# A change to a kernel

A Trainium2 kernel in raw Bass. Each change is traced through the code before it is run; then its result is given, and at the end why.

## The inputs

From the reference program:

~~~python
D_MODEL = 1024
BATCH = 1
SEQ = 2048
DEPTH = 2
GRID_W = 64
CTX_LEN = 256
D_MIX = 1024
FOUR_GROUPS = 4
FOUR_DIM = 64
D_FOUR = FOUR_GROUPS * FOUR_DIM
NA_HEADS = 6
NA_HEAD_DIM = 64
D_NA = NA_HEADS * NA_HEAD_DIM
NA_KH = 8
NA_KW = 16
GLA_HEADS = 4
GLA_DK = 48
GLA_DV = 96
D_GLA_K = GLA_HEADS * GLA_DK
D_GLA_V = GLA_HEADS * GLA_DV
GLA_RANK = 16
GLA_TAU = 16.0
GLA_CHUNK = 64
ROPE_BASE = 10000.0
EPS = 1e-6
IN_SIZES = (D_FOUR, D_FOUR, D_NA, D_NA, D_NA, D_NA, D_GLA_K, D_GLA_K, D_GLA_V, D_GLA_V, GLA_RANK, GLA_RANK)
D_IN = sum(IN_SIZES)
IN_SPLITS = tuple(int(s) for s in np.cumsum(IN_SIZES)[:-1])
_first_inputs = first_inputs
_narrow_inputs = first_inputs
DEPTH_2 = 1
N_HEADS = 8
HEAD_DIM = 64
ATTN_WIDTH = N_HEADS * HEAD_DIM
DILATIONS = ((128, 1), (512, 4), (2048, 16))
BLK = 128
ROPE_THETA = 10000.0
GMLP_GROUPS = 4
GMLP_WIDTH = D_MODEL // 2
GMLP_GROUP_DIM = GMLP_WIDTH // GMLP_GROUPS
CHUNK = 128
IN_COLS = 4 * ATTN_WIDTH + 3 * GMLP_WIDTH
def setup_inputs(seed=0):
    out = dict(first_inputs(seed))
    for name, value in second_inputs(seed + 1).items():
        if name != "x":
            out[name + "_2"] = value
    return out
def setup_inputs(seed=0):
    import zlib
    import numpy as np
    out = dict(_drawn_inputs(seed))
    spreads = {}
    factors = {'ctx': 3.016,
     'q_norm_2': 8.0,
     'k_norm_2': 8.0,
     'ln_v_g_2': 5.587,
     'ln_v_b_2': 6.109,
     'b_spatial_2': 2.918,
     'g_ple_2': 2.861,
     'b_ple_gate_2': 2.991}
    for name, (base, spread) in spreads.items():
        noise = np.random.default_rng([zlib.crc32(name.encode()), seed]).standard_normal(out[name].shape)
        drawn = base * np.exp(spread * noise) if base else spread * noise
        out[name] = __import__('jax').numpy.asarray(drawn.astype(out[name].dtype))
    for name, factor in factors.items():
        out[name] = (out[name] * factor).astype(out[name].dtype)
    return out
~~~

## The kernel

This version passes the check below. Parts that the changes do not touch are left out, as marked.

~~~python
import math
import numpy as np
import concourse.bass as bass
from concourse import mybir
from contextlib import contextmanager
F32 = mybir.dt.float32
F32R = mybir.dt.float32r
I32 = mybir.dt.int32
ALU = mybir.AluOpType
ACT = mybir.ActivationFunctionType
AX = mybir.AxisListType
D = 1024
KC = D // 128
LX, LC = 2048, 256
LT = LX + LC
NT = LT // 128
NX = LX // 128
DEPTH = 2
EPS = 1e-6
D_FOUR, D_NA, D_GK, D_GV = 256, 384, 192, 384
NA_H, NA_D = 6, 64
GRID = 64
ROWS = LX // GRID
KH, KW = 8, 16
GH, GDK, GDV, RANK, CH = 4, 48, 96, 16, 64
# ... lines 26 to 34 left out
HIGHEST = 3e38
class Phase:
    def __init__(self, nc, name):
        self.nc, self.name = nc, name
    def sb(self, name, shape, dt=F32):
        return self.nc.alloc_sbuf_tensor(f"{self.name}_{name}", list(shape), dt)
    def ps(self, name, shape=(128, 512)):
        return self.nc.alloc_psum_tensor(f"{self.name}_{name}", list(shape), F32)
    def sem(self, name):
        return self.nc.alloc_semaphore(f"{self.name}_{name}")
class Split:
    def __init__(self, alloc, name, shape):
        self.hi, self.lo = alloc(f"{name}_hi", shape, F32R), alloc(f"{name}_lo", shape, F32R)
# ... lines 48 to 60 left out
class FirstTokens:
    def __init__(self, P, nc, area, src, eps, stored=None):
        self.nc, self.eps, self.stored = nc, eps, stored
        self.xb = [x.rearrange("p (t d) -> p t d", t=2) for x in (area[:, 0:2 * D], area[:, 2 * D:4 * D])]
        self.ss = P.sb("ss", [128, 2, 4])
        self.x_in = [P.sem(f"x_in{j}") for j in range(3)]
        self.ss_ok, self.xn_ok = P.sem("ss_ok"), P.sem("xn_ok")
        self.src = src
    def load(self, sp, h):
# ... lines 70 to 73 left out
        sp.dma_start(self.xb[h % 3], self.src(g).rearrange("(t p) d -> p t d", p=128)[:, t:t + 2, :]).then_inc(self.x_in[h % 3], 16)
    def squares(self, act, h, out):
# ... lines 76 to 79 left out
        act.activation(self.ss[:, h % 2, 2:4], self.ss[:, h % 2, 0:2], ACT.Sqrt, scale=1.0 / D, bias=self.eps[:, 0:1]).then_inc(self.ss_ok, 1)
    def norm(self, dve, h):
        nc, ss = self.nc, self.ss
# ... lines 83 to 140 left out
                    last = nc.tensor.transpose(tp[:, j * 128:(j + 1) * 128], arow[:, j * 128:(j + 1) * 128], keep["ident"][:, :])
# ... lines 142 to 172 left out
        self.bank = bank
        self.at = {n: r for r, n in enumerate(n for n, (c, a, b) in enumerate(blocks) if c in self.chunks and a < LX)}
# ... lines 175 to 202 left out
class Modulation:
    def __init__(self, P, nc, io, keep, area):
        self.nc, self.io, self.keep = nc, io, keep
# ... lines 206 to 217 left out
        self.sums = P.ps("msums", (128, 1024))
# ... lines 219 to 222 left out
    def pool(self, pool):
# ... lines 224 to 227 left out
        for j, (l, c0) in enumerate(self.chunks):
            if j < self.NG:
# ... lines 230 to 233 left out
                for r in range(2):
                    pool.dma_start(self.brow[r:r + 1, :], io["b_ada"][l:l + 1, c0:c0 + 512]).then_inc(self.b_in, 16)
            for k in range(KC):
# ... lines 237 to 239 left out
                pool.dma_start(self.w[i % 3][:, :], wv[l:l + 1, k, :, c0:c0 + 512].rearrange("a p n -> p (a n)")).then_inc(self.w_in[i % 3], 16)
# ... lines 241 to 257 left out
            nc.tensor.transpose(self.cols[:, 4 * KC:6 * KC], self.bt[:, :], self.keep["ident"][64:64 + 2 * KC, 64:64 + 2 * KC])
# ... lines 259 to 314 left out
class TokenTurn:
    def __init__(self, P, nc, io, hT, ident, scale, area, stored):
        self.stored = stored
        self.nc, self.io, self.hT, self.ident, self.scale = nc, io, hT, ident, scale
# ... lines 319 to 355 left out
        for kk in (0, 2):
# ... lines 357 to 371 left out
        for kk in (1, 3):
# ... lines 373 to 380 left out
        for kk in (1, 2, 3):
# ... lines 382 to 388 left out
    def done(self, eng):
        eng.wait_ge(self.tp_ok, 4 * self.NH)
        eng.wait_ge(self.lo_ok, 3 * self.NH)
def norm_project_cm(P, nc, tokens, hT, ident, scale_of, shift_of, normed, ahead, w, dst, ends, area, rotation, mod=None):
# ... lines 393 to 413 left out
    with nc.Block() as block:
        @block.sync
        def _(sp):
# ... lines 417 to 431 left out
            def store(n):
                c, a, b = blocks[n]
                if n in rotation.at:
                    sp.wait_ge(rotation.rot_ok, rotation.at[n] + 1)
                else:
                    sp.wait_ge(ev_act if n % 2 else ev_dve, n // 2 + 1)
                sp.dma_start(dst(c, a, b), zo[n % 4][:, 0:b - a]).then_inc(z_out[n % 4], 16)
            for n, (c, a, b) in enumerate(blocks):
# ... lines 440 to 445 left out
                elif n == first[c] and c + 1 == NC:
                    sp.wait_ge(rotation.rot_ok, len(rotation.at))
# ... lines 448 to 523 left out
        def _(dve):
            def split(c):
# ... lines 526 to 530 left out
                nc.vector.tensor_tensor(wb[c % 2].lo[:, :, :], raw[c % 2][:, :, :], wb[c % 2].hi[:, :, :].bitcast(F32), ALU.subtract).then_inc(w_ok, 1)
# ... lines 532 to 600 left out
class FirstChunk:
# ... lines 602 to 604 left out
        self.src, self.width = src, width
    def load(self, sp):
        sp.dma_start(self.raw[:, :, 0:self.width], self.src).then_inc(self.w_in, 16)
# ... lines 608 to 612 left out
        self.bank = [P.ps(f"dbank{j}") for j in range(4)]
        (self.c_in, self.z_in, self.g_mm, self.g_ev, self.ln_ok, self.b_ok, self.b_out) = [P.sem(n) for n in (
            "dc_in", "dz_in", "dg_mm", "dg_ev", "dln_ok", "db_ok", "db_out")]
        self.at = {sum(tiles[:c]) + 3 * j + 1: 5 * c + j for c in range(4) for j in range(5)}
# ... lines 617 to 675 left out
def project_tm(P, nc, hT, first, w, dst, widths, funcs, tiles, heads=None, spatial=None, decays=None, turn=None):
    n_chunks, width = len(funcs), max(widths)
    at = [sum(tiles[:c]) for c in range(n_chunks + 1)]
# ... lines 679 to 687 left out
    with nc.Block() as block:
        @block.sync
        def _(sp):
# ... lines 691 to 701 left out
            for c in range(n_chunks):
# ... lines 703 to 707 left out
                for t in range(tiles[c]):
# ... lines 709 to 719 left out
                    sp.dma_start(dst(c, t), zo[n % 3][:, 0:widths[c]]).then_inc(z_out[n % 3], 16)
# ... lines 721 to 762 left out
        def _(dve):
            def split(c):
                dve.wait_ge(w_in, 16 * (c + 1))
                for k in range(KC):
# ... lines 767 to 771 left out
                    if k % 2 == 0:
                        nc.vector.tensor_tensor(wb.lo[:, k, s], raw[:, k, s], wb.hi[:, k, s].bitcast(F32), ALU.subtract).then_inc(lo_dve, 1)
# ... lines 774 to 793 left out
        def _(pool):
            def split(c):
                for k in range(1, KC, 2):
                    pool.wait_ge(hi_ok, KC * c + k + 1)
                    s = slice(0, widths[c])
                    nc.gpsimd.tensor_tensor(wb.lo[:, k, s], raw[:, k, s], wb.hi[:, k, s].bitcast(F32), ALU.subtract).then_inc(lo_pool, 1)
# ... lines 800 to 812 left out
        def _(act):
            if turn:
                turn.act(act, 0)
            for c in range(n_chunks):
                for t in range(tiles[c]):
# ... lines 818 to 829 left out
                    if decays and n in decays.at:
                        decays.act(act, decays.at[n])
                    if spatial and c == n_chunks - 1:
                        spatial.act(act, t)
QR, QC = 8, 16
PADR = 98
class KeyWindow:
    def __init__(self, r0, c0):
        self.r0, self.c0 = r0, c0
        rows = range(min(max(r0 - KH // 2, 0), ROWS - KH), min(max(r0 + QR - 1 - KH // 2, 0), ROWS - KH) + KH)
        self.m0 = min(max(c0 - KW // 2, 0), GRID - 24)
        self.nc = 31 if 0 < c0 < GRID - QC else 24
        inner = 0 < r0 < ROWS - QR
        self.k0, self.nr = rows[0], len(rows)
        self.step = 5 if inner and self.nc == 24 else 4
        if inner:
            self.nr = -(-self.nr // self.step) * self.step
        self.parts = [min(self.step, self.nr - x) for x in range(0, self.nr, self.step)]
        self.width = self.nr * self.nc
        self.kind = (0 if r0 == 0 else 1 if inner else 2, 0 if c0 == 0 else 2 if c0 == GRID - QC else 1)
    def chunks(self):
        return [(self.k0 + self.step * j, n, n * self.nc) for j, n in enumerate(self.parts)]
    def query_rows(self, rows):
        return rows[0:LX].rearrange("(r c) d -> r c d", c=GRID)[self.r0:self.r0 + QR, self.c0:self.c0 + QC, :]
def key_windows():
    all_ = [KeyWindow(r, c) for r in range(0, ROWS, QR) for c in range(0, GRID, QC)]
    seq = [(1, 1), (1, 0), (1, 2), (0, 1), (2, 1), (0, 0), (0, 2), (2, 0), (2, 2)]
    return seq, sorted(all_, key=lambda w: seq.index(w.kind))
class Neighbourhood:
    def __init__(self, P, last):
        self.last = last
# ... lines 861 to 868 stand in the diff
            "q_in", "k_in", "pad_ok", "pad_in", "pad_out", "near_in", "zero_ok")]
        self.lines_in, self.mask_ok, self.table_ok = P.sem("lines_in"), P.sem("mask_ok"), P.sem("table_ok")
    def load_bias(self, eng, l, io):
        eng.wait_ge(self.pad_ok, 1)
        eng.dma_start(self.pad[4:94, 8:39], io["rpb"][l:l + 1, :, :, :].rearrange("a h r c -> (a h r) c")).then_inc(self.pad_in, 16)
        eng.wait_ge(self.pad_in, 16)
        base = io["rpb_pad"][0, 0, 0:1]
        copies = bass.AP(base.tensor, base.offset, [[QC * 48, PADR], [48, QC], [1, 48]])
        eng.dma_start(copies, self.pad[:, None, :].to_broadcast([PADR, QC, 48])).then_inc(self.pad_out, 16)
    def load_lines(self, eng, io):
        for x in range(3):
            r0, c0 = (0, QR, ROWS - QR)[x], (0, QC, GRID - QC)[x]
            rows, cols = io["col_mask"][2 * r0:2 * r0 + 1, :], io["col_mask"][c0:c0 + 1, :]
            eng.dma_start(self.lines[:, 0, x, :], bass.AP(rows.tensor, rows.offset, [[2 * GRID, QR], [0, QC], [1, GRID]])).then_inc(self.lines_in, 16)
            eng.dma_start(self.lines[:, 1, x, :], bass.AP(cols.tensor, cols.offset, [[0, QR], [GRID, QC], [1, GRID]])).then_inc(self.lines_in, 16)
    def load_tokens(self, eng, io):
        eng.dma_start(self.q[:, :, :], io["zcm"][2:5, :, 0:LX if self.last else LT].rearrange("c p t -> p c t")).then_inc(self.q_in, 16)
        eng.dma_start(self.kk[:, :, :], io["zcm"][5:8, :, :].rearrange("c p t -> p c t")).then_inc(self.k_in, 16)
    def load_near(self, eng, io, r):
        if r == 0:
            eng.wait_ge(self.pad_out, 16)
        base = io["rpb_pad"][0, 0, 0:1]
        for h in range(NA_H):
            at = base.offset + (7 - r + 15 * h) * QC * 48 + 15
            src = bass.AP(base.tensor, at, [[47, QC], [QC * 48, 16], [1, 32]])
# ... lines 894 to 899 stand in the diff
        r0, c0 = (0, QR, ROWS - QR)[w.kind[0]], (0, QC, GRID - QC)[w.kind[1]]
        k0, m0 = w.k0 - w.r0 + r0, w.m0 - w.c0 + c0
        rows, cols = self.lines[:, 0, w.kind[0], 2 * k0:2 * (k0 + w.nr):2], self.lines[:, 1, w.kind[1], m0:m0 + w.nc]
        if y >= 2:
            eng.wait_ge(self.table_ok, y)
        eng.tensor_tensor(grid(self.mask[:, 0:w.width]), rows[:, :, None].to_broadcast([128, w.nr, w.nc]),
                          cols[:, None, :].to_broadcast([128, w.nr, w.nc]), ALU.add).then_inc(self.mask_ok, 1)
# ... lines 907 to 913 stand in the diff
        nc.vector.memset(self.table[0][:, :, 512:512 + LC], 0.0)
        dve.wait_ge(self.lines_in, 16 * 6)
        dve.wait_ge(self.near_in, 16 * NA_H * QR)
        self.build(dve, 0)
def fourier_phase(nc, l, io, keep, na):
    with phase(nc, f"four{l}") as P:
        dch = P.sb("dch", [128, 2, 2, 256])
        wf = P.sb("wf", [128, 2, 256])
        w2 = P.sb("w2", [128, 2, 512])
        fx = P.sb("fx", [128, 2, LT])
# ... lines 924 to 929 left out
        acc = [P.ps(f"acc{b}") for b in range(6)]
        fx_in, w_in, d1_in, d2_in, w2_mm, w2_ok, ab_mm, ab_dve, ab_act, y_mm, y_ev, o_mm, o_ev = [P.sem(s) for s in (
            "fx_in", "w_in", "d1_in", "d2_in", "w2_mm", "w2_ok", "ab_mm", "ab_dve", "ab_act", "y_mm", "y_ev",
            "o_mm", "o_ev")]
# ... lines 934 to 936 left out
        NAB = N2 if na.last else N2 + 2
        LF = LX if na.last else LT
        yrows = io["four_y"].rearrange("(p t) c -> p t c", t=N2)
        NO = 16 if na.last else 16 + 2
        with nc.Block() as block:
            @block.sync
            def _(sp):
# ... lines 944 to 949 left out
                na.load_bias(sp, l, io)
                na.load_lines(sp, io)
                na.load_tokens(sp, io)
                for t in range(N2):
                    sp.wait_ge(y_ev, t + 1)
                    sp.dma_start(yrows[:, t, :], yo[t % 4][:, :]).then_inc(y_out[t % 4], 16)
                    if t < QR:
                        na.load_near(sp, io, t)
                for j in range(4):
                    sp.wait_ge(y_out[j], 16 * (N2 // 4))
                sp.wait_ge(y_mm, N2)
                for j in range(4):
                    sp.dma_start(ab[:, 4 * j:4 * j + 4, :],
                                 io["four_y"][j * 512:(j + 1) * 512, :].rearrange("(a p) c -> p a c", p=128)).then_inc(yi_in[j], 16)
# ... lines 964 to 969 stand in the diff
                        dst = io["mix"][0:LX, 0:256].rearrange("(a b c) d -> b a c d", a=16, b=16)[n, :, :, :]
                        pool.dma_start(dst, fo[n % 3][:, :]).then_inc(o_out[n % 3], 16)
                    else:
                        pool.dma_start(io["mix"][LX + (n - 16) * 128:LX + (n - 15) * 128, 0:256],
                                       fo[n % 3][:, :]).then_inc(o_out[n % 3], 16)
                for j in range(3):
                    pool.wait_ge(o_out[j], 16 * ((NO + 2 - j) // 3))
            @block.tensor
            def _(pe):
                pe.wait_ge(w_in, 32)
# ... lines 980 to 987 left out
                for t in range(NAB):
                    if t >= 2:
                        pe.wait_ge(ab_act if t % 2 else ab_dve, t // 2)
                    for k in range(2):
                        lhs = fx[:, k, t:LX:N2] if t < N2 else fx[:, k, LX + (t - N2) * 128:LX + (t - N2 + 1) * 128]
# ... lines 993 to 1006 left out
                for n in range(NO):
                    if n >= 2:
                        pe.wait_ge(o_ev, n - 1)
# ... lines 1010 to 1022 left out
            def _(dve):
# ... lines 1024 to 1029 left out
                na.bias(nc, dve)
                for n in range(NO):
# ... lines 1032 to 1034 left out
                    nc.vector.tensor_copy(fo[n % 3][:, :], acc[n % 2][:, 0:256]).then_inc(o_ev, 1)
            @block.scalar
            def _(act):
                for t in range(1, NAB, 2):
                    act.wait_ge(ab_mm, t + 1)
                    act.activation(ab[:, t, :], acc[3][:, :], ACT.Copy).then_inc(ab_act, 1)
                for t in range(N2):
                    act.wait_ge(y_mm, t + 1)
                    if t >= 4:
                        act.wait_ge(y_out[t % 4], 16 * (t // 4))
                    act.activation(yo[t % 4][:, :], acc[4 + t % 2][:, :], ACT.Copy).then_inc(y_ev, 1)
def neighbourhood_phase(nc, l, io, keep, na, pre):
# ... lines 1047 to 1065 stand in the diff
        o_out = [P.sem(f"o_out{j}") for j in range(2)]
        v_in = [P.sem(f"v_in{j}") for j in range(2)]
        windows = na.windows
        NWIN = len(windows)
        tiles = windows + [None] * (0 if na.last else LC // 128)
        units = [(i, h) for i in range(len(tiles)) for h in range(NA_H)]
        NU = len(units)
        NP = NU // 2
        first = 4 * NA_H
        kind_of = [na.kinds.index(w.kind) for w in windows]
        first_tile = [kind_of.index(y) for y in range(len(na.kinds))]
# ... lines 1077 to 1089 stand in the diff
                def load_v(i):
                    w = windows[i]
                    if i >= 2:
                        sp.wait_ge(pv_mm, NPT * (i - 1))
                    for j, (r, n, nk) in enumerate(w.chunks()):
                        src = io["ztm"][0:LX, 1024:1024 + D_NA].rearrange("(r c) d -> r c d", c=GRID)[r:r + n, w.m0:w.m0 + w.nc, :]
                        sp.dma_start(v[i % 2][0:nk, j, :], src).then_inc(v_in[i % 2], 16)
                load_v(0)
                sp.dma_start(vc[:, :, :], io["ztm"][LX:LT, 1024:1024 + D_NA].rearrange("(t p) c -> p t c", p=128)).then_inc(vc_in, 16)
                load_v(1)
# ... lines 1100 to 1131 stand in the diff
                            if y >= 2:
                                pool.wait_ge(m_ok, NA_H * i)
                            na.build(pool, y)
            @block.tensor
            def _(pe):
                def score_pair(p):
                    i, c = units[2 * p][0], units[2 * p][1] // 2
                    w = tiles[i]
                    if p >= 1:
                        pe.wait_ge(m_ok, 2 * p)
                    if c == 0:
                        pe.wait_ge(qt_ok, i + 1)
                    for h in range(2):
# ... lines 1145 to 1164 stand in the diff
                    for bk, j, nk, c0 in ks:
                        if bk == 1:
                            last = nc.tensor.transpose(tpb[0:nk, j * 128:(j + 1) * 128], s_sb[n % 3][:, c0:c0 + nk], keep["ident"][:, :])
                    last.then_inc(tb_mm, 1)
                def values(p):
                    i, c = units[2 * p][0], p % NPT
                    pe.wait_ge(ta_ev, 2 * p + 2)
                    pe.wait_ge(tb_ev, 2 * p + 2)
                    if p >= 1:
# ... lines 1174 to 1180 stand in the diff
                            last = nc.tensor.matmul(otp[64 * h:64 * h + 64, 0:128],
                                                    vs[0:nk, j, (2 * c + h) * 64:(2 * c + h + 1) * 64], pt[p % 2][0:nk, h, 4 * bk + j, :],
                                                    start=(m == 0), stop=(m == len(ks) - 1), skip_group_check=True)
                    last.then_inc(pv_mm, 1)
                def back(p):
                    i, c = units[2 * p][0], p % NPT
                    pe.wait_ge(ot_ev, p + 1)
                    if c == 0 and i >= 1:
                        pe.wait_ge(o_ev, i)
                    nc.tensor.transpose(ops[:, c * 128:(c + 1) * 128], ot[p % 2][:, :], keep["ident"][:, :]).then_inc(back_mm, 1)
                pe.wait_ge(na.k_in, 16)
                score_pair(0)
                for p in range(NP + 2):
# ... lines 1194 to 1199 left out
                    if p < NP:
                        transposes(2 * p + 1)
                    if p == 1:
                        pe.wait_ge(vc_in, 16)
                    if 1 <= p <= NP:
                        values(p - 1)
            @block.vector
            def _(dve):
                def softmax_max(n):
                    i, h = units[n]
                    wl = width(i)
# ... lines 1211 to 1227 stand in the diff
                    if n >= 4:
                        dve.wait_ge(pv_mm, n // 2 - 1)
# ... lines 1230 to 1236 stand in the diff
                    dve.wait_ge(back_mm, NPT * (i + 1))
                    dve.wait_ge(e_ok, NA_H * (i + 1))
                    if i >= 2:
                        dve.wait_ge(o_out[i % 2], 16 * (i // 2))
                    nc.vector.reciprocal(rd[:, i % 2, :], st[:, i % 2, :, 3])
                    dve.drain()
                    nc.vector.tensor_tensor(o[i % 2][:, :].rearrange("p (h d) -> p h d", d=64),
                                            ops[:, 0:D_NA].rearrange("p (h d) -> p h d", d=64),
                                            rd[:, i % 2, :, None].to_broadcast([128, NA_H, 64]), ALU.mult).then_inc(o_ev, 1)
                nc.vector.memset(pre.ls[:, :], math.log(GDK ** -0.5)).then_inc(pre.ls_ok, 1)
                softmax_max(0)
                softmax_max(1)
                for n in range(NU + 4):
# ... lines 1250 to 1255 left out
                    if n >= NA_H and (n - 4) % NA_H == NA_H - 1:
                        out((n - 4) // NA_H)
            @block.scalar
            def _(act):
                def exps(n):
                    i, h = units[n]
                    w = width(i) + LC
                    act.wait_ge(m_ok, n + 1)
                    if h == 0 and i >= 2:
                        act.wait_ge(o_ev, i - 1)
                    m = st[:, i % 2, h, :]
                    act.activation(s_sb[n % 3][:, 0:w], s_sb[n % 3][:, 0:w], ACT.Exp, scale=-1.0, bias=m[:, 1:2],
                                   accum_out=m[:, 3:4]).then_inc(e_ok, 1)
                def values_out(p):
                    act.wait_ge(pv_mm, p + 1)
                    if p >= 2:
                        act.wait_ge(back_mm, p - 1)
                    act.activation(ot[p % 2][:, :], otp[:, 0:128], ACT.Copy).then_inc(ot_ev, 1)
                exps(0)
                for n in range(NU):
# ... lines 1276 to 1281 left out
                    act.wait_ge(tb_mm, n + 1)
                    if n >= 4:
                        act.wait_ge(pv_mm, n // 2 - 1)
                    act.activation(pt[n // 2 % 2][:, n % 2, 4:6, :], tpb[:, 0:256].rearrange("p (a b) -> p a b", b=128), ACT.Copy).then_inc(tb_ev, 1)
                values_out(NP - 1)
def gla_phase(nc, l, io, keep, wo, pre):
# ... lines 1288 to 1293 left out
    with phase(nc, f"gla{l}") as P:
# ... lines 1295 to 1303 left out
        S = P.sb("S", [128, 2, NCH, GDV])
        at = P.sb("at", [128, 2, 2, CH])
        asum = [P.sb(f"asum{j}", [128, 2, CH]) for j in range(2)]
        o = [P.sb(f"o{j}", [128, 2 * GDV]) for j in range(2)]
        bank = [P.ps(f"bank{n}") for n in range(8)]
# ... lines 1309 to 1316 left out
        tiles = linear_tiles(l)
# ... lines 1318 to 1323 left out
        q_in, k_in, v_in = P.sem("q_in"), P.sem("k_in"), P.sem("v_in")
# ... lines 1325 to 1327 left out
        with nc.Block() as block:
            @block.sync
            def _(sp):
# ... lines 1331 to 1337 left out
                sp.dma_start(q[:, 0:LQ], io["zcm"][9, :, 0:LQ]).then_inc(q_in, 16)
# ... lines 1339 to 1456 left out
            def _(dve):
# ... lines 1458 to 1466 left out
                def queries_decayed(d):
                    dve.wait_ge(m["exp_q"], d + 1)
                    dve.wait_ge(q_in, 16)
# ... lines 1470 to 1486 left out
                def masked(g):
# ... lines 1488 to 1494 left out
                    nc.vector.tensor_tensor(asum[g % 2][:, :, :], at[:, :, 0, :], at[:, :, 1, :], ALU.add).then_inc(m["a_ok"], 1)
# ... lines 1496 to 1604 left out
def linear_tiles(l):
    tiles = [n for j in range(NX // 2) for n in (NX // 2 - 1 - j, NX // 2 + j)]
# ... lines 1607 to 1610 left out
class OutputWeights:
# ... lines 1612 to 1618 left out
        self.lo = [self.lo_rows[k // 2][:, (k % 2) * D:(k % 2 + 1) * D] for k in range(KC)]
# ... lines 1620 to 1640 left out
    def low(self, nc, pool, j):
        k, c = j // 2, slice(512 * (j % 2), 512 * (j % 2 + 1))
        pool.wait_ge(self.hi_ok, k + 1)
        nc.gpsimd.tensor_tensor(self.lo[k][:, c], self.raw[k][:, c], self.hi[:, k, c].bitcast(F32), ALU.subtract).then_inc(self.lo_ok, 1)
def normed_rows(io, t):
    return io["z2"][t * 128:(t + 1) * 128, D:2 * D] if t < NX else io["z2"][(t - NX) * 128:(t - NX + 1) * 128, 2 * D:3 * D]
class TokenStores:
# ... lines 1648 to 1652 left out
        self.last = nc.alloc_semaphore(f"tok{l}_last")
    def normed(self, eng, tile):
        t = self.seq.index(tile)
        if t == self.n - 1:
            eng.wait_ge(self.last, 16)
        else:
            eng.wait_ge(self.xno[t % 2], 16 * (t // 2 + 1))
    def residuals(self, eng):
        for j, sem in enumerate(self.xo):
            eng.wait_ge(sem, 16 * ((self.n + len(self.xo) - 1 - j) // len(self.xo)))
def out_phase(nc, l, io, keep, wo, stored):
# ... lines 1664 to 1670 left out
    with phase(nc, f"out{l}") as P:
# ... lines 1672 to 1679 left out
        ss = P.sb("ss", [128, 2, 2, GH])
# ... lines 1681 to 1690 left out
        gate_in, ss_ok, sr_ok, m_ok, t_mm, t_dve, t_act, y_mm, y_ok, x_ok = [P.sem(s) for s in (
# ... lines 1692 to 1695 left out
        with nc.Block() as block:
            @block.sync
            def _(sp):
                for t in range(NO):
                    rows = slice(seq[t] * 128, (seq[t] + 1) * 128)
                    if t >= 2:
                        sp.wait_ge(m_ok, t - 1)
# ... lines 1703 to 1729 left out
            def _(dve):
                def mixed(t):
# ... lines 1732 to 1736 left out
                    nc.vector.tensor_reduce(ss[:, j, 0, :], sq[:, :, :], AX.X, ALU.add).then_inc(ss_ok, 1)
# ... lines 1738 to 1747 left out
                    nc.vector.tensor_tensor(g, g, sq[:, :, :], ALU.mult).then_inc(m_ok, 1)
                def taken(t):
# ... lines 1750 to 1753 left out
                    for i in range(2):
                        if i:
                            dve.wait_ge(t_act, t + 1)
                        src = tp[j][i][:, :].rearrange("p (a b) -> p a b", b=128)
# ... lines 1758 to 1806 left out
            def _(act):
                def root(t):
                    act.wait_ge(ss_ok, t + 1)
                    act.activation(ss[:, t % 2, 1, :], ss[:, t % 2, 0, :], ACT.Sqrt, scale=1.0 / GDV, bias=keep["eps"][:, 0:1]).then_inc(sr_ok, 1)
# ... lines 1811 to 1853 left out
            def _(pe):
                def transposes(t):
                    pe.wait_ge(m_ok, t + 1)
# ... lines 1857 to 1876 left out
class HeadNormRope:
    def __init__(self, P, nc, io, keep, area):
        self.nc, self.io, self.keep = nc, io, keep
# ... lines 1880 to 1889 left out
        self.ss = P.sb("ss", [128, 2, 2, HB])
# ... lines 1891 to 1893 left out
    def load(self, sp):
        io = self.io
        for dst, src in ((self.pos_i[:, :], io["positions"]), (self.inv[:, :], bcast_rows(io["inv_freq"], 32)),
                         (self.wqk[:, 0, :], bcast_rows(io["q_norm"], HD)), (self.wqk[:, 1, :], bcast_rows(io["k_norm"], HD))):
            sp.dma_start(dst, src).then_inc(self.cst_in, 16)
# ... lines 1899 to 1946 left out
    def dve(self, dve, u, bank, out, bank_read, stored, stores):
# ... lines 1948 to 1955 left out
        nc.vector.tensor_reduce(self.ss[:, j, 0, :], self.sq[j][:, :, :], AX.X, ALU.add).then_inc(self.ss_ok, 1)
# ... lines 1957 to 1986 left out
        self.nc, self.io, self.keep = nc, io, keep
# ... lines 1988 to 2017 left out
class FinalWeights:
# ... lines 2019 to 2029 left out
    def stored(self, eng, t):
        eng.wait_ge(self.sto[t % 3], 16 * (t // 3 + 1))
# ... lines 2032 to 2038 left out
        self.ss = P.sb("hss", [128, 2, NX])
    def load_gate(self, sp, io, k):
        src = io["w_ple_gate"][k * 128:(k + 1) * 128, :] if k < KC else io["w_ple_proj"][(k - KC) * 128:(k - KC + 1) * 128, :]
        sp.dma_start(self.rows[:, k, :], src).then_inc(self.rows_in[k], 16)
    def split(self, nc, pool, raw, k):
# ... lines 2044 to 2046 left out
        nc.gpsimd.tensor_tensor(self.wo.lo[:, k, :], raw[k % 2][:, :], self.wo.hi[:, k, :].bitcast(F32), ALU.subtract).then_inc(self.lo_ok, 1)
def branch_phase(nc, io, keep, fw):
# ... lines 2049 to 2057 left out
    with phase(nc, "br") as P:
# ... lines 2059 to 2065 left out
        s_sb = [P.sb(f"s{j}", [128, 2, 2, 256]) for j in range(2)]
# ... lines 2067 to 2069 left out
        S = [[P.ps(f"S{h}{j}") for j in range(2)] for h in range(2)]
        T = [P.ps(f"T{a}") for a in range(2)]
        O, OT = P.ps("O"), P.ps("OT")
        (band_in, s_mm, m_ok, e_ok, x_mm, x_ev, pv_mm, ot_ev, back_mm, o_ev) = [P.sem(n) for n in (
            "band_in", "s_mm", "m_ok", "e_ok", "x_mm", "x_ev", "pv_mm", "ot_ev", "back_mm", "o_ev")]
# ... lines 2075 to 2088 left out
        def queries(h, p, n):
            _, r, c, b = blocks[n]
            return qT[64 * h:64 * h + 64, p, c + r * 128 * b:c + r * (128 * (b + 1) - 1) + 1:r]
# ... lines 2092 to 2095 left out
        with nc.Block() as block:
            @block.sync
            def _(sp):
# ... lines 2099 to 2103 left out
                def load_v(n):
                    if n >= 5:
                        sp.wait_ge(pv_mm, 2 * (n - 3))
                    sp.dma_start(vp[n % 5][:, :], value_rows(n)).then_inc(lv[n % 5], 16)
# ... lines 2108 to 2183 left out
                        last = nc.tensor.transpose(O[:, c:c + 128], ot[s % 2][:, a, :], keep["ident"][:, :])
# ... lines 2185 to 2208 left out
            def _(dve):
                def maxima(s):
# ... lines 2211 to 2214 left out
                    c0 = 128 * halves(n)[0]
                    for a in range(2):
                        if s >= 2:
                            dve.wait_ge(t_mm[a], s - 1)
                        for h in range(2):
                            c = 512 + 4 * (s % 2) + 2 * a + h
                            last = nc.vector.tensor_tensor_reduce(out=s_sb[s % 2][:, a, h, c0:256], in0=S[h][s % 2][:, 256 * a + c0:256 * a + 256],
                                                                  in1=band[:, blocks[n][0], c0:256], scale=-1.0, scalar=HIGHEST, op0=ALU.add, op1=ALU.min,
                                                                  accum_out=o[n % 3][:, c:c + 1])
                    last.then_inc(m_ok, 1)
                def take(s, a):
# ... lines 2226 to 2228 left out
                    src = T[a][:, :].rearrange("p (a b) -> p a b", b=128)
# ... lines 2230 to 2245 left out
            def _(act):
                def taken(u):
                    t = u // 2
                    act.wait_ge(x_mm, u + 1)
                    if u % 2:
                        dst, src = kT[:, :, :, 8 * t:8 * t + 8], T[1][:, :].rearrange("p (a m c) -> p a c m", m=8, c=16)
                    else:
                        dst, src = qT[:, :, t * 128:(t + 1) * 128], T[1][:, :].rearrange("p (a b) -> p a b", b=128)
                    act.activation(dst, src, ACT.Copy).then_inc(x_ev, 1)
                def exps(s):
                    n = s // 2
                    act.wait_ge(m_ok, s + 1)
                    c0 = 128 * halves(n)[0]
# ... lines 2259 to 2283 left out
def mixed_phase(nc, io, keep, fw):
    with phase(nc, "mo") as P:
# ... lines 2286 to 2296 left out
        TD, TE, SG = P.ps("TD"), P.ps("TE"), P.ps("SG")
# ... lines 2298 to 2304 left out
        with nc.Block() as block:
# ... lines 2306 to 2361 left out
                    last = nc.tensor.transpose(TD[:, g * 128:(g + 1) * 128], ws[:, g, :], keep["ident"][:, :])
# ... lines 2363 to 2374 left out
            def _(dve):
# ... lines 2376 to 2413 left out
                def take(t):
# ... lines 2415 to 2417 left out
                    src = TD[:, :].rearrange("p (a b) -> p a b", b=128)
# ... lines 2419 to 2471 left out
def last_phase(nc, io, keep, fw):
    with phase(nc, "fin") as P:
# ... lines 2474 to 2481 left out
        wl = P.sb("wl", [128, 4, D], F32R)
        accG = [P.ps(f"accG{i}") for i in range(2)]
        accP = [P.ps(f"accP{i}") for i in range(2)]
        TD, TE, TP = P.ps("TD"), P.ps("TE"), P.ps("TP")
        hi = lambda k: fw.wo.hi[:, k, :] if k < KC else fw.wo.lo[:, k - KC, :]
        lo = lambda k: fw.wo.lo[:, k + 2, :] if k < KC - 2 else wl[:, k - KC + 2, :]
# ... lines 2488 to 2495 left out
        with nc.Block() as block:
# ... lines 2497 to 2528 left out
                        last = nc.tensor.transpose(TP[:, k * 128:(k + 1) * 128], pl[t % 2][:, k * 128:(k + 1) * 128], keep["ident"][:, :])
# ... lines 2530 to 2558 left out
            def _(dve):
# ... lines 2560 to 2565 left out
                def take(t):
# ... lines 2567 to 2571 left out
                    hi, lo = hT[t % 2].hi, hT[t % 2].lo
# ... lines 2573 to 2661 left out
def first_layer(nc, l, io, keep, before, stored):
    last = l == DEPTH - 1
    xin = (lambda g: io["x"] if g < 4 else io["ctx"]) if l == 0 else (lambda g: io["z2"][0:LX, D:2 * D] if g < 4 else io["z2"][0:LC, 2 * D:3 * D])
    with phase(nc, f"tw{l}") as W:
# ... lines 2666 to 2670 left out
        with nc.cleanup_on_exit():
# ... lines 2672 to 2681 left out
            with phase(nc, f"tm{l}") as P:
                tiles = [NX if last else NT] * 2 + [NT] * 2
# ... lines 2684 to 2686 left out
    with phase(nc, f"pre{l}") as Q:
        pre = LinearInputs(Q, nc)
        with phase(nc, f"nain{l}") as P:
            na = Neighbourhood(P, last)
# ... lines 2691 to 2697 left out
def program(nc, io):
    keep = {
        "ident": nc.alloc_sbuf_tensor("ident", [128, 128], F32),
        "eps": nc.alloc_sbuf_tensor("eps", [128, 1], F32),
        "cs": nc.alloc_sbuf_tensor("cs", [128, KC, 2], F32),
        "shift": nc.alloc_sbuf_tensor("shift", [128, KC, 2], F32),
        "scale": nc.alloc_sbuf_tensor("scale", [128, KC, 2], F32),
        "g_in": nc.alloc_sbuf_tensor("g_in", [128, KC], F32),
# ... lines 2706 to 2721 left out
        before, stored = stored, TokenStores(nc, l, 7 if l == DEPTH - 1 else 5)
        first_layer(nc, l, io, keep, before, stored)
    second_block(nc, io, keep, stored)
def laid_out(a):
    f = lambda n: np.ascontiguousarray(a[n])
    sizes = (256, 256, 384, 384, 384, 384, 192, 192, 384, 384, 16, 16)
    at = np.cumsum((0,) + sizes)
    w = f("w_in")
    fx, fg, nq, nk, nv, ng, gq, gk, gv, gg, zf, zb = (w[:, :, at[i]:at[i + 1]] for i in range(12))
# ... lines 2731 to 2767 left out
def shape_tables():
# ... lines 2769 to 2803 left out
    same = (s_ // CH) == (t_ // CH)
    t["gla_mask"] = np.stack([same & (s_ <= t_), same & (s_ >= t_)], 1).astype(np.int32)
    cq = np.arange(GRID)
    st = np.clip(cq - KW // 2, 0, GRID - KW)
# ... lines 2808 to 2831 left out
~~~

## The check

Each version is built for the chip and then run in the instruction-level simulator with its race detector on. The run must end, and the outputs must be finite and agree with the reference within bounds. A version can fail by a data race, a semaphore race, a deadlock, NaN or inf, wrong values, a read of memory that it has not written, or a refusal by the build. The simulator fills memory that was never written with NaN and refuses most reads of bytes that still belong to an earlier tile. The race detector takes semaphore waits and drains, with what follows from them, as order. Queue order serves between TensorE's matmuls and transposes, except in the row-tile case below; on another engine it does not order a compute instruction's write after an earlier compute instruction's read, whatever the distance. It also counts as data races, when nothing orders them, two engines on one PSUM bank and 32-partition quadrant, reads included; two matmuls from different row tiles of one tiling mode into one bank and quadrant; and two Pool instructions in which different Q7 cores both read or both write the same 16 partitions, the cores being counted from each operand's start partition. A wait on an engine's compute instruction covers its earlier compute instructions. Most reads of SBUF or PSUM bytes last written under another tensor's name are refused, padding included.

## Change 1, to the kernel above

~~~diff
--- before.py
+++ after.py
@@ -861,8 +861,9 @@
         self.kinds, self.windows = key_windows()
         self.q = P.sb("q", [128, 3, LX if last else LT])
         self.kk = P.sb("k", [128, 3, LT])
+        self.qt, self.qt_ok = [P.sb(f"qt{j}", [128, NA_H // 2, 128]) for j in range(3)], P.sem("qt_ok")
         self.near = P.sb("near", [128, NA_H, 16, 32])
-        self.table = [P.sb("tab0", [128, NA_H, 512 + LC])]
+        self.table = [P.sb("tab0", [128, NA_H // 2, 1024 + LC])]
         self.lines, self.mask = P.sb("lines", [128, 2, 3, GRID]), P.sb("mask", [128, 496])
         self.pad = P.sb("pad", [PADR, 48])
         self.q_in, self.k_in, self.pad_ok, self.pad_in, self.pad_out, self.near_in, self.zero_ok = [P.sem(s) for s in (
@@ -894,6 +895,15 @@
             eng.dma_start(self.near[QC * r:QC * (r + 1), h, :, :], src).then_inc(self.near_in, 16)
     def clear(self, nc, pool):
         nc.gpsimd.memset(self.pad[:, :], 0.0).then_inc(self.pad_ok, 1)
+    def queries(self, nc, i):
+        if i < len(self.windows):
+            w = self.windows[i]
+            src = self.q[:, :, 0:LX].rearrange("p x (r c) -> p x r c", c=GRID)[:, :, w.r0:w.r0 + QR, w.c0:w.c0 + QC]
+            dst = self.qt[i % 3][:, :, :].rearrange("p x (r c) -> p x r c", c=QC)
+        else:
+            at = LX + 128 * (i - len(self.windows))
+            src, dst = self.q[:, :, at:at + 128], self.qt[i % 3][:, :, :]
+        nc.gpsimd.tensor_scalar(dst, src, NA_D ** -0.5, None, ALU.mult).then_inc(self.qt_ok, 1)
     def build(self, eng, y):
         w = next(w for w in self.windows if w.kind == self.kinds[y])
         grid = lambda x: x.rearrange("p (r c) -> p r c", c=w.nc)
@@ -907,7 +917,8 @@
         eng.wait_ge(self.mask_ok, y + 1)
         a, b = w.k0 - w.r0 + 4, w.m0 - w.c0 + 8
         for h in range(NA_H):
-            last = eng.tensor_tensor(grid(self.table[y % 2][:, h, 512 - w.width:512]), self.near[:, h, a:a + w.nr, b:b + w.nc],
+            at = 512 + LC if h % 2 else 512 - w.width
+            last = eng.tensor_tensor(grid(self.table[y % 2][:, h // 2, at:at + w.width]), self.near[:, h, a:a + w.nr, b:b + w.nc],
                                      grid(self.mask[:, 0:w.width]), ALU.add)
         last.then_inc(self.table_ok, 1)
     def bias(self, nc, dve):
@@ -964,6 +975,9 @@
             @block.gpsimd
             def _(pool):
                 na.clear(nc, pool)
+                pool.wait_ge(na.q_in, 16)
+                for i in range(3):
+                    na.queries(nc, i)
                 for n in range(NO):
                     pool.wait_ge(o_ev, n + 1)
                     if n < 16:
@@ -1047,19 +1061,18 @@
     with phase(nc, f"na{l}") as P:
         q, kk = na.q, na.kk
         NPT = NA_H // 2
-        na.table.append(P.sb("tab1", [128, NA_H, 512 + LC]))
+        na.table.append(P.sb("tab1", [128, NPT, 1024 + LC]))
         v = [P.sb(f"v{j}", [128, 4, D_NA]) for j in range(2)]
         vc = P.sb("vc", [128, LC // 128, D_NA])
-        qt = [P.sb(f"qt{j}", [128, NPT, 128]) for j in range(3)]
-        qt_ok = P.sem("qt_ok")
+        qt, qt_ok = na.qt, na.qt_ok
         s_sb = [P.sb(f"s{j}", [128, 496 + LC]) for j in range(3)]
         pt = [P.sb(f"pt{j}", [128, 2, 6, 128]) for j in range(2)]
         ot = [P.sb(f"ot{j}", [128, 128]) for j in range(2)]
         st = P.sb("st", [128, 2, NA_H, 4])
         rd = P.sb("rd", [128, 2, NA_H])
         o = [P.sb(f"o{j}", [128, D_NA]) for j in range(2)]
-        sp_ps = [P.ps(f"sp{j}", (128, 1024)) for j in range(2)]
-        tpa, tpb = P.ps("tpa"), P.ps("tpb")
+        sp_ps = P.ps("sp", (128, 1536))
+        tpa, tpb = [P.ps(f"tpa{j}") for j in range(2)], P.ps("tpb")
         ops, otp = P.ps("ops"), P.ps("otp")
         (vc_in, s_mm, m_ok, e_ok, ta_mm, tb_mm, ta_ev, tb_ev, pv_mm, ot_ev, back_mm, o_ev) = [P.sem(s) for s in (
             "vc_in", "s_mm", "m_ok", "e_ok", "ta_mm", "tb_mm", "ta_ev", "tb_ev", "pv_mm", "ot_ev", "back_mm", "o_ev")]
@@ -1077,13 +1090,14 @@
         v_loaded = [sum(len(w.parts) for w in windows[i % 2:i + 1:2]) for i in range(NWIN)]
         def width(i):
             return tiles[i].width if tiles[i] else 0
-        def key_tiles(i):
-            out, c0 = [], 0
+        def key_tiles(i, h):
+            out, c0 = [], LC if h % 2 else 0
+            ctx = 0 if h % 2 else width(i)
             if tiles[i]:
                 for j, (_, _, nk) in enumerate(tiles[i].chunks()):
                     out.append((0, j, nk, c0))
                     c0 += nk
-            return out + [(1, j, 128, c0 + j * 128) for j in range(LC // 128)]
+            return out + [(1, j, 128, ctx + j * 128) for j in range(LC // 128)]
         with nc.Block() as block:
             @block.sync
             def _(sp):
@@ -1100,32 +1114,22 @@
                 for i, w in enumerate(tiles):
                     if i == 2:
                         pre.load(sp, io)
+                    if i + 2 < NWIN:
+                        load_v(i + 2)
                     sp.wait_ge(o_ev, i + 1)
                     dst = w.query_rows(io["mix"][:, 256:640]) if w else io["mix"][LX + (i - NWIN) * 128:LX + (i - NWIN + 1) * 128, 256:640]
                     sp.dma_start(dst, o[i % 2][:, :]).then_inc(o_out[i % 2], 16)
-                    if i + 2 < NWIN:
-                        load_v(i + 2)
                 for j in range(2):
                     sp.wait_ge(o_out[j], 16 * (len(tiles) // 2))
             @block.gpsimd
             def _(pool):
                 def queries(i):
-                    w = tiles[i]
-                    if i == 0:
-                        pool.wait_ge(na.q_in, 16)
                     if i >= 3:
                         pool.wait_ge(s_mm, NPT * (i - 2))
-                    if w:
-                        src = q[:, :, 0:LX].rearrange("p x (r c) -> p x r c", c=GRID)[:, :, w.r0:w.r0 + QR, w.c0:w.c0 + QC]
-                        dst = qt[i % 3][:, :, :].rearrange("p x (r c) -> p x r c", c=QC)
-                    else:
-                        src, dst = q[:, :, LX + 128 * (i - NWIN):LX + 128 * (i - NWIN + 1)], qt[i % 3][:, :, :]
-                    nc.gpsimd.tensor_scalar(dst, src, NA_D ** -0.5, None, ALU.mult).then_inc(qt_ok, 1)
-                queries(0)
-                queries(1)
+                    na.queries(nc, i)
                 nc.gpsimd.memset(na.table[1][:, :, 512:512 + LC], 0.0).then_inc(na.zero_ok, 1)
                 for i in range(len(tiles)):
-                    if i + 2 < len(tiles):
+                    if i >= 1 and i + 2 < len(tiles):
                         queries(i + 2)
                     for y in range(1, len(na.kinds)):
                         if i == first_tile[y - 1]:
@@ -1145,20 +1149,21 @@
                         d = slice(64 * h, 64 * h + 64)
                         if w:
                             ks = kk[d, c, 0:LX].rearrange("p (r c) -> p r c", c=GRID)[:, w.k0:w.k0 + w.nr, w.m0:w.m0 + w.nc]
-                            nc.tensor.matmul(sp_ps[h][:, 512 - w.width:512], qt[i % 3][d, c, :], ks, start=True, stop=True)
+                            at = 512 + 2 * LC if h else 512 - w.width
+                            nc.tensor.matmul(sp_ps[:, at:at + w.width], qt[i % 3][d, c, :], ks, start=True, stop=True)
                     for h in range(2):
                         d = slice(64 * h, 64 * h + 64)
-                        last = nc.tensor.matmul(sp_ps[h][:, 512:512 + LC], qt[i % 3][d, c, :], kk[d, c, LX:LT], start=True, stop=True)
+                        last = nc.tensor.matmul(sp_ps[:, 512 + LC * h:512 + LC * (h + 1)], qt[i % 3][d, c, :], kk[d, c, LX:LT], start=True, stop=True)
                     last.then_inc(s_mm, 1)
                 def transposes(n):
                     i, h = units[n]
                     pe.wait_ge(e_ok, n + 1)
-                    ks = key_tiles(i)
-                    if n >= 1:
-                        pe.wait_ge(ta_ev, n)
+                    ks = key_tiles(i, h)
+                    if n >= 2:
+                        pe.wait_ge(ta_ev, n - 1)
                     local = [x for x in ks if x[0] == 0]
                     for _, j, nk, c0 in local:
-                        last = nc.tensor.transpose(tpa[0:nk, j * 128:(j + 1) * 128], s_sb[n % 3][:, c0:c0 + nk], keep["ident"][:, :])
+                        last = nc.tensor.transpose(tpa[n % 2][0:nk, j * 128:(j + 1) * 128], s_sb[n % 3][:, c0:c0 + nk], keep["ident"][:, :])
                     (last if local else pe.drain()).then_inc(ta_mm, 1)
                     if n >= 1:
                         pe.wait_ge(tb_ev, n)
@@ -1174,7 +1179,7 @@
                         pe.wait_ge(ot_ev, p)
                     if c == 0 and i < NWIN:
                         pe.wait_ge(v_in[i % 2], 16 * v_loaded[i])
-                    ks = key_tiles(i)
+                    ks = key_tiles(i, 0)
                     for m, (bk, j, nk, _) in enumerate(ks):
                         vs = vc if bk else v[i % 2]
                         for h in range(2):
@@ -1211,17 +1216,19 @@
                     dve.wait_ge(s_mm, n // 2 + 1)
                     if n >= 3:
                         dve.wait_ge(tb_mm, n - 2)
-                    ps, ss, m = sp_ps[h % 2], s_sb[n % 3], st[:, i % 2, h, :]
+                    ss, m = s_sb[n % 3], st[:, i % 2, h, :]
+                    lo = 512 + LC if h % 2 else 512 - wl
                     if wl:
                         y = kind_of[i]
                         if h == 0 and first_tile[y] == i:
                             dve.wait_ge(na.table_ok, y + 1)
                             if y == 1:
                                 dve.wait_ge(na.zero_ok, 1)
-                        nc.vector.tensor_tensor_reduce(out=ss[:, 0:wl + LC], in0=ps[:, 512 - wl:512 + LC], in1=na.table[y % 2][:, h, 512 - wl:512 + LC],
+                        nc.vector.tensor_tensor_reduce(out=ss[:, 0:wl + LC], in0=sp_ps[:, lo:lo + wl + LC],
+                                                       in1=na.table[y % 2][:, h // 2, lo - LC * (h % 2):lo - LC * (h % 2) + wl + LC],
                                                        scale=-1.0, scalar=HIGHEST, op0=ALU.add, op1=ALU.min, accum_out=m[:, 1:2]).then_inc(m_ok, 1)
                         return
-                    nc.vector.tensor_scalar(ss[:, 0:LC], ps[:, 512:512 + LC], -1.0, HIGHEST, ALU.mult, ALU.min, accum_out=m[:, 1:2]).then_inc(m_ok, 1)
+                    nc.vector.tensor_scalar(ss[:, 0:LC], sp_ps[:, lo:lo + LC], -1.0, HIGHEST, ALU.mult, ALU.min, accum_out=m[:, 1:2]).then_inc(m_ok, 1)
                 def probs_out(n):
                     i, h = units[n]
                     dve.wait_ge(ta_mm, n + 1)
@@ -1230,7 +1237,7 @@
                     if tiles[i]:
                         nk, nj = tiles[i].step * tiles[i].nc, len(tiles[i].parts)
                         nc.vector.tensor_copy(pt[n // 2 % 2][0:nk, n % 2, 0:nj, :],
-                                              tpa[0:nk, 0:128 * nj].rearrange("p (a b) -> p a b", b=128)).then_inc(ta_ev, 1)
+                                              tpa[n % 2][0:nk, 0:128 * nj].rearrange("p (a b) -> p a b", b=128)).then_inc(ta_ev, 1)
                     else:
                         dve.drain().then_inc(ta_ev, 1)
                 def out(i):
~~~

### Trace

1. The hunks, in order.
- `Neighbourhood.__init__`: `qt` (3 × [128, 3, 128]) and `qt_ok` move here; `tab0` goes from [128, 6, 768] to [128, 3, 1280].
- New method `queries`: the GpSimd `tensor_scalar` from `q` into `qt[i % 3]`, incrementing `qt_ok`.
- `build`: even heads write table columns `512 - w.width:512`, odd heads `768:768 + w.width`, in row `h // 2`.
- `fourier_phase` Pool block: a wait on `q_in` and `queries` 0, 1, 2.
- `neighbourhood_phase` allocations: `tab1` reshaped; two `sp` tensors of 1024 columns become one of 1536; `tpa` becomes two banks.
- `key_tiles(i, h)`: column order in `s_sb` depends on head parity.
- SP loop: `load_v(i + 2)` moves ahead of the `o_ev` wait.
- Pool loop: `queries(0)`, `queries(1)`, `queries(2)` and the `q_in` wait leave this phase.
- `score_pair`: new output columns in `sp_ps`.
- `transposes`, `probs_out`: `tpa[n % 2]`, wait relaxed to `ta_ev, n - 1`.
- `values`: `key_tiles(i, 0)`.
- `softmax_max`: new slices of `sp_ps` and the table.

2. PSUM space. Before: 2 + 2 banks for `sp`, then `tpa`, `tpb`, `ops`, `otp`, 8 in all. After: 1536 fp32 columns are 3 banks, `tpa0`, `tpa1`, `tpb`, `ops`, `otp` add 5, again 8. Each table shrinks from 4608 to 3840 columns per partition.

3. Moved queries. In the Fourier phase Pool runs `pool.wait_ge(na.q_in, 16)` before three `tensor_scalar` instructions that read `q` and write `qt0`, `qt1`, `qt2`. `load_tokens` on SP follows `load_bias`, which waits on `pad_ok`; `na.clear` increments that before Pool's new wait, so no cycle forms. The operands are SBUF and start at partition 0, so each Q7 core keeps its own 16 partitions. `qt_ok` reaches 3 there. In the next phase `queries(i + 2)` runs for i ≥ 1, giving 3, 4, … up to `len(tiles) - 1`; tile i needs `pe.wait_ge(qt_ok, i + 1)`, which the count meets. `queries(3)` overwrites `qt[0]` after `pool.wait_ge(s_mm, NPT * (i - 2))` = 3, the three pairs of tile 0. That wait closes the overwrite.

4. Table layout. An interior window has `nr` 16 and `nc` 31, width 496. Even heads write columns 16:512, odd heads 768:1264, inside 1280. Both memsets cover `[:, :, 512:512 + LC]` = 512:768. The even read is `512 - wl : 768`. The odd read has `lo` = 768, so it starts at `lo - LC` = 512 and runs to 768 + wl: zeros first, then bias. Every column read was written under the table's own name.

5. Score layout for odd heads. The read of `sp_ps` starts at 768 and is wl + 256 long: context scores at 768:1024, local scores at 1024:1024 + wl, since `at = 512 + 2 * LC` = 1024 for h = 1. `s_sb` then holds context at 0:256 and local from 256, which `key_tiles` matches with `c0 = LC`, `ctx = 0`. For even heads local starts at 0 and `ctx = width(i)`. `values` uses only `bk, j, nk`, which parity does not alter. For a context tile with odd h, `lo` = 768 and `ctx` = 0 agree. The arithmetic is consistent.

6. Which banks does `score_pair` write? With `sp_ps` as three banks (columns 0:512, 512:1024, 1024:1536), pair p = 0 issues:
- local h = 0: columns `512 - w.width:512`, first bank, operands on partitions 0:64;
- local h = 1: 1024:1520, third bank, operands on partitions 64:128;
- context h = 0: `512 + LC * 0 : 512 + LC * 1` = 512:768, second bank, operands `qt[i % 3][d, c, :]` and `kk[d, c, LX:LT]` with d = 0:64;
- context h = 1: 768:1024, second bank, d = 64:128.
Each output fits one bank. Each spans all 128 output partitions, since `qt` supplies 128 columns.

7. Are the two context matmuls a conflict? The Trainium skill, "TensorE: Matmul & The Clock Gate", states that the row position of a matmul's tile follows the start partition of its operands in SBUF. With K = 64 and `d = slice(64 * h, 64 * h + 64)`, h = 0 is the row tile at 0 and h = 1 the row tile at 64, both of the same shape (64 rows, 128 columns). The Trainium skill, "PSUM — Partial Sum Buffer", states that different row tiles may not access one bank at the same time, that software must synchronise them, and that disjoint columns of one bank and quadrant still collide. In the loop `for h in range(2): ... last = nc.tensor.matmul(sp_ps[:, 512 + LC * h:512 + LC * (h + 1)], ...)` no wait or drain stands between the two; the only increment is `last.then_inc(s_mm, 1)` after both. Before the change they went to `sp_ps[0]` and `sp_ps[1]`, separate tensors in separate banks. The check denies queue order across row tiles and counts exactly this pair as a data race. It arises at p = 0 of layer 0 and on every pair after it.

8. Accumulation bits. The second `start=True` in the shared bank clears bits, not data, and each matmul is a whole group with `stop=True`, so columns 512:768 keep their values.

9. Reuse of `sp_ps` against VectorE. `softmax_max(n)` waits `s_mm, n // 2 + 1`; `score_pair(p)` waits `m_ok, 2 * p`, which covers both reads of pair p − 1. For p = 1 that is `m_ok` ≥ 2, units 0 and 1. TensorE and VectorE stay apart on these banks.

10. Double `tpa`. `transposes(n)` writes `tpa[n % 2]`, last read by `probs_out(n - 2)`, which brings `ta_ev` to n − 1; the wait is `pe.wait_ge(ta_ev, n - 1)`. For n = 2 it needs 1, for n = 51 it needs 50. `probs_out(n)` waits `ta_mm, n + 1` and reads the same parity, a bank other than the one `transposes(n + 1)` writes. The reuse of `s_sb` still rests on `tb_mm, n - 2`.

11. Earlier `load_v`. At i = 0, `load_v(2)` waits `pv_mm, NPT * (i - 1)` = 3, the value matmuls of tile 0, before overwriting `v[0]`. TensorE passed its `v_in[0]` wait for tile 0 before those matmuls, so the new increments cannot meet that wait. At i = 1, `load_v(3)` waits `pv_mm` ≥ 6, which needs `o_ev` of tile 0 at most and no store that SP still holds back; `out(i)` needs the store of tile i − 2, issued two trips earlier. At i = 13, `load_v(15)` is the last. No cycle follows from the printed lines; the loop bodies at lines 1194 to 1199 and 1250 to 1255 are left out.

12. Weighing. Space, indices, semaphore counts and buffer reuse close in steps 2 to 5 and 8 to 11. One fault stands: two matmuls from row tiles 0 and 64 into the second bank of `sp_ps`, on all four quadrants, with nothing but queue order between them. It does not depend on the schedule and is met at the first `score_pair` of layer 0. The forecast is a data race reported as a PSUM bank conflict.

Verdict before the run: it fails with a data race (chance of passing: 5 in 100).

### Result

The version failed with a data race.

~~~text
PsumBankConflict: PSUM bank conflict (core 0): PE WRITE(na0_sp) and the earlier PE WRITE(na0_sp) both use PSUM bank 1, partitions 0-31, and nothing orders them: the earlier instruction is PE instruction #3576 and engine PE is only synchronized with PE instructions through #3573. PSUM collision: two Tensor Engine matmuls from different row tiles (stationary operands at SBUF partitions 0 and 64, tiling mode 64x128) write the same PSUM bank quadrant (partitions 0-127 and 0-127) without ordering. The PE array runs different row tiles of one tiling mode concurrently; on trn2 this is NRT error 1004 (PSUM_COLLISION) at 4 or more fp32 columns per matmul and silently wrong sums at 1-2 columns.
Prior Instruction I-6936 :  PE Matmult out=[dt.float32@na0_sp_set+512:[[1536, 128], [1, 256]]] in=[dt.float32@nain0_k_set+2048:[[6912, 64], [1, 256]], dt.float32@nain0_qt0_set:[[384, 64], [1, 128]]] start_tensor_calc=True stop_tensor_calc=True tile_size=(64, 128) tile_position=(0, 0) 
Current Instruction I-6937 :  PE Matmult out=[dt.float32@na0_sp_set+768:[[1536, 128], [1, 256]]] in=[dt.float32@nain0_k_set+444416:[[6912, 64], [1, 256]], dt.float32@nain0_qt0_set+24576:[[384, 64], [1, 128]]] start_tensor_calc=True stop_tensor_calc=True tile_size=(64, 128) tile_position=(64, 0)  update:S[na0_s_mm]++1
~~~

## Trying a fix

Step 7 found this fault: I-6936 writes column 512 of na0_sp from tile (0, 0), I-6937 column 768 from tile (64, 0), both in bank 1, unordered. A repair must order them; another bank is not free, since step 2 counts all 8.

~~~diff
--- before.py
+++ after.py
@@ -1154,4 +1154,6 @@
                     for h in range(2):
                         d = slice(64 * h, 64 * h + 64)
+                        if h:
+                            pe.drain()
                         last = nc.tensor.matmul(sp_ps[:, 512 + LC * h:512 + LC * (h + 1)], qt[i % 3][d, c, :], kk[d, c, LX:LT], start=True, stop=True)
                     last.then_inc(s_mm, 1)
~~~

The drain stands between the two context matmuls, so the row tile at 64 starts after the write from row tile 0 has ended. The next pair waits for `m_ok`, which follows `s_mm` of this one, so pairs stay ordered too. The drain waits for no semaphore, changes no count and takes no space. The remaining risk is a second fault behind the first, in the moved loads, the moved queries or left-out lines; steps 3 and 9 to 11 make that small. Chance of passing: 87 in 100.

The patched version passed the check.

The run confirms that the drain orders the pair in the simulator; the patched version was not run on a chip. It cures the fault and, where it stands, adds no order beyond what a wait on the first context matmul would give. The overlap of the two context matmuls is given up. "another bank is not free" holds for window tiles only: a context tile leaves the first and third banks of `sp_ps` unused.

## Why change 1 failed

The rule that decides the case is in the Trainium skill, "PSUM — Partial Sum Buffer": different row tiles may not access one bank at once, and software must synchronise them. The earlier kernel issued this pair unsynchronised too, protected by `sp_ps[h]`, a separate tensor and bank per head.

A chip would likely be harmed (not run): the message puts the error at 4 or more fp32 columns per matmul, and these write 256.

The trace in hindsight. Step 7 decided it, on the bank map of step 6; both hold. The patched version leaves the other hunks alone, so its pass settles for the simulator what step 11 rested partly on left-out loop bodies for: the moved `load_v` causes no deadlock. The relaxed `ta_ev, n - 1` wait of step 10 and the moved queries of step 3 passed in the same run, though none of them was tested alone. The trace named no second fault, and the run showed none.

To carry over. When PSUM tensors are merged to free banks, list the bank of each matmul output beside the start partition of its operands. Two matmuls from different row tiles of one tiling mode into one bank and quadrant need a semaphore wait or a drain between them, or separate banks, even at disjoint columns.
